# A change to a kernel

A Trainium2 kernel in Tile for eight cores. Each change is traced through the code before it is run; then its result is given, and at the end why.

## The inputs

From the reference program:

~~~python
D_MODEL = 1024
BATCH = 1
SEQ = 2048
DEPTH = 1
PLE_DIM = 256
HG_HEADS = 8
HG_KEY = 128
HG_VAL = 128
HG_KWIDTH = HG_HEADS * HG_KEY
HG_WIDTH = HG_HEADS * HG_VAL
HG_CHUNK = 64
S5_GROUP = 16
S5_WIDTH = 512
S5_GROUPS = S5_WIDTH // S5_GROUP
S5_STATE = 64
DT_MIN = 0.001
DT_MAX = 0.1
NORM_EPS = 1e-6
IN_SIZES = (HG_KWIDTH, HG_KWIDTH, HG_WIDTH, HG_WIDTH, S5_WIDTH, S5_WIDTH, D_MODEL, D_MODEL)
IN_COLS = HG_KWIDTH * 2 + HG_WIDTH * 2 + S5_WIDTH * 2 + D_MODEL * 2
kernel_name = "hybrid_hgrn2_s5_gated_block"
_drawn_inputs = setup_float32
def setup_float32(seed: int = 0) -> dict:
    key = jax.random.key(0)
    ks = jax.random.split(key, 24)
    n = lambda k, shape, scale: jax.random.normal(k, shape, jnp.float32) * scale
    L, G, N, C = DEPTH, S5_GROUPS, S5_STATE, S5_GROUP
    a_im_base = jnp.pi * jnp.arange(N, dtype=jnp.float32)
    return {
        "x": n(ks[0], (BATCH, SEQ, D_MODEL), 1.0),
        "p": n(ks[1], (DEPTH, BATCH, SEQ, PLE_DIM), 1.0),
        "norm_g": 1.0 + n(ks[2], (L, D_MODEL), 0.02),
        "w_in": n(ks[3], (L, D_MODEL, IN_COLS), D_MODEL ** -0.5),
        "hg_lb": n(ks[4], (DEPTH + 1, HG_KWIDTH), 0.1),
        "hg_norm_g": 1.0 + n(ks[5], (L, HG_WIDTH), 0.02),
        "w_o_hg": n(ks[6], (L, HG_WIDTH, D_MODEL), HG_WIDTH ** -0.5),
        "s5_a_re": -0.5 + n(ks[7], (L, G, N), 0.01),
        "s5_a_im": a_im_base[None, None, :] + n(ks[8], (L, G, N), 0.01),
        "s5_log_dt": jax.random.uniform(ks[9], (L, G), jnp.float32, math.log(DT_MIN), math.log(DT_MAX)),
        "s5_b_re": n(ks[10], (L, G, N, C), (2.0 * C) ** -0.5),
        "s5_b_im": n(ks[11], (L, G, N, C), (2.0 * C) ** -0.5),
        "s5_c_re": n(ks[12], (L, G, C, N), N ** -0.5),
        "s5_c_im": n(ks[13], (L, G, C, N), N ** -0.5),
        "s5_d": n(ks[14], (L, G, C), 1.0),
        "w_glu": n(ks[15], (L, S5_WIDTH, 2 * S5_WIDTH), S5_WIDTH ** -0.5),
        "b_glu": n(ks[16], (L, 2 * S5_WIDTH), 0.01),
        "w_o_s5": n(ks[17], (L, S5_WIDTH, D_MODEL), S5_WIDTH ** -0.5),
        "w_out": n(ks[18], (L, D_MODEL, D_MODEL), D_MODEL ** -0.5),
        "ple_norm_g": 1.0 + n(ks[19], (L, D_MODEL), 0.02),
        "w_ple": n(ks[20], (L, PLE_DIM, D_MODEL), PLE_DIM ** -0.5),
        "w_ple_gate": n(ks[21], (L, D_MODEL, D_MODEL), D_MODEL ** -0.5),
        "final_norm_g": 1.0 + n(ks[22], (D_MODEL,), 0.02),
    }
def setup_float32(seed=0):
    import zlib
    import numpy as np
    out = dict(_drawn_inputs(seed))
    spreads = {}
    factors = {'norm_g': 4.389,
     'hg_norm_g': 60.724,
     's5_a_re': 64.0,
     's5_a_im': 52.616,
     's5_log_dt': 53.472,
     's5_b_re': 64.0,
     's5_b_im': 64.0,
     's5_c_re': 64.0,
     's5_c_im': 64.0,
     'b_glu': 168.24,
     'ple_norm_g': 200.0,
     'final_norm_g': 22.472,
     'p': 3.542,
     'w_ple': 3.544,
     'w_ple_gate': 5.042}
    for name, (base, spread) in spreads.items():
        noise = np.random.default_rng([zlib.crc32(name.encode()), seed]).standard_normal(out[name].shape)
        drawn = base * np.exp(spread * noise) if base else spread * noise
        out[name] = __import__('jax').numpy.asarray(drawn.astype(out[name].dtype))
    for name, factor in factors.items():
        out[name] = (out[name] * factor).astype(out[name].dtype)
    return out
def setup_inputs():
    return {k: jnp.asarray(v).astype(jnp.bfloat16) for k, v in setup_float32(0).items()}
~~~

## The kernel

This version passes the check below.

~~~python
import math
from contextlib import ExitStack
import ml_dtypes
import numpy as np
import concourse.bass as bass
from concourse import mybir
BF = mybir.dt.bfloat16
F32 = mybir.dt.float32
U8 = mybir.dt.uint8
ALU = mybir.AluOpType
ACT = mybir.ActivationFunctionType
ds = bass.ds
AXES = ("core_a", "core_b", "hbm")
EPS = 1e-6
TWO_PI = 2.0 * math.pi
MAGIC = 12582912.0
GELU_C = math.sqrt(2.0 / math.pi)
MULT, ADD, SUB, MAX, MIN = ALU.mult, ALU.add, ALU.subtract, ALU.max, ALU.min
LOGEXP = "natural_log_exp_and_others"
CLAMP = 43.0
def input_shard_spec():
    return {
        "hg_lb": (None, AXES),
        "hg_norm_g": (None, AXES),
        "s5_a_re": (None, AXES, None),
        "s5_a_im": (None, AXES, None),
        "s5_log_dt": (None, AXES),
        "s5_b_re": (None, AXES, None, None),
        "s5_b_im": (None, AXES, None, None),
        "s5_c_re": (None, AXES, None, None),
        "s5_c_im": (None, AXES, None, None),
        "s5_d": (None, AXES, None),
    }
CF_KEEP, CF_RMASK, CF_EXPO, CF_IOT, CF_SGN, CF_N = 0, 64, 576, 592, 657, 660
def _consts(nc):
    bf = ml_dtypes.bfloat16
    cb = np.zeros((128, 256), np.float32)
    cb[:, 0:128] = np.eye(128)
    cb[:, 128:256] = 1.0
    s = np.arange(128) % 64
    t = np.arange(64)
    cf = np.zeros((128, CF_N), np.float32)
    cf[:, CF_KEEP : CF_KEEP + 64] = t[None, :] >= s[:, None]
    cf[:, CF_RMASK : CF_RMASK + 512] = np.arange(512) % 64 != 0
    cf[:, CF_EXPO : CF_EXPO + 16] = np.array([7, 6, 5, 4, 3, 2, 1, 0, 1, 2, 3, 4, 5, 6, 7, 8], np.float32)
    cf[:, CF_IOT : CF_IOT + 65] = np.arange(65)
    sg = np.ones(128, np.float32)
    sg[64:] = -1.0
    cf[:, CF_SGN] = sg
    cf[:, CF_SGN + 1] = -sg
    return nc.inline_tensor(cb.astype(bf), name="cst_b"), nc.inline_tensor(cf, name="cst_f")
def kernel(tc, ins, outs):
    nc = tc.nc
    V, G, S, T, Q = nc.vector, nc.gpsimd, nc.scalar, nc.tensor, nc.sync
    cbd, cfd = _consts(nc)
    pid = nc.partition_id()
    GROUPS = [list(range(8))]
    x = ins["x"][0]
    w_in = ins["w_in"][0].rearrange("(k p) n -> p k n", p=128)
    out = outs[0][0]
    def tt(eng, o, a, b, op):
        eng.tensor_tensor(o, a, b, op)
    def sigm(dst, src, tmp, scale=-1.0):
        S.activation(tmp, src, ACT.Exp, scale=scale)
        S.activation(tmp, tmp, ACT.Ln, bias=1.0)
        S.activation(dst, tmp, ACT.Exp, scale=-1.0)
    with ExitStack() as es:
        cp = es.enter_context(tc.sbuf_pool(name="cp", bufs=1))
        ps = es.enter_context(tc.psum_pool(name="ps", bufs=2))
        def PS(tag, shape=(128, 512), dt=F32, name=None):
            return ps.tile(list(shape), dt, name=name or tag, tag=tag)
        S.preload_act_table_set(LOGEXP)
        cb = cp.tile([128, 256], BF, name="cb")
        cf = cp.tile([128, CF_N], F32, name="cf")
        ident = cb[:, 0:128]
        ones = cb[:, 128:256]
        keep = cf[:, CF_KEEP : CF_KEEP + 64]
        rmask = cf[:, CF_RMASK : CF_RMASK + 512]
        expo = cf[:, CF_EXPO : CF_EXPO + 16]
        iot = cf[:, CF_IOT : CF_IOT + 65]
        sgn = cf[:, CF_SGN : CF_SGN + 1]
        nsgn = cf[:, CF_SGN + 1 : CF_SGN + 2]
        wh = cp.tile([128, 8, 576], BF, name="wh")
        xT = [cp.tile([128, 8, 512], BF, name=f"xT{b}", tag=f"xT{b}") for b in range(4)]
        def load_wh(dst, src, n):
            Q.dma_start(wh[:, :, dst : dst + n], w_in[:, :, ds(pid * n + src, n)])
        def load_x(b):
            Q.dma_start_transpose(xT[b][:], x[512 * b : 512 * b + 512, :])
        vg_raw = cp.tile([8, 128], BF, name="vg_raw")
        vec_raw = cp.tile([48, 128], BF, name="vec_raw")
        G.memset(vec_raw[:], 0.0)
        G.dma_start(vg_raw[:, :], ins["norm_g"][0].rearrange("(k p) -> k p", p=128))
        G.dma_start(cb[:], cbd[:, :])
        G.dma_start(vec_raw[25:27, :], ins["hg_lb"][:, :])
        G.dma_start(vec_raw[32:36, 0:64], ins["s5_a_re"][0])
        G.dma_start(vec_raw[36:40, 0:64], ins["s5_a_im"][0])
        G.dma_start(vec_raw[24:25, :], ins["hg_norm_g"][:, :])
        G.dma_start(vec_raw[8:16, :], ins["ple_norm_g"][0].rearrange("(k p) -> k p", p=128))
        G.dma_start(vec_raw[16:24, :], ins["b_glu"][0].rearrange("(k p) -> k p", p=128))
        G.dma_start(vec_raw[40:48, :], ins["final_norm_g"][:].rearrange("(k p) -> k p", p=128))
        ldt_b = cp.tile([128, 4], BF, name="ldt_b")
        G.dma_start(ldt_b[:], ins["s5_log_dt"][0].partition_broadcast(128))
        B1b = cp.tile([128, 4, 16], BF, name="B1b")
        G.dma_start(B1b[0:64], ins["s5_b_re"][0].rearrange("g n c -> n g c"))
        G.dma_start(B1b[64:128], ins["s5_b_im"][0].rearrange("g n c -> n g c"))
        Cr = cp.tile([64, 2, 128], BF, name="Cr")
        G.dma_start(Cr[:, 0, 0:64], ins["s5_c_re"][0].rearrange("g c n -> (g c) n"))
        G.dma_start(Cr[:, 0, 64:128], ins["s5_c_im"][0].rearrange("g c n -> (g c) n"))
        Db = cp.tile([128, 1], BF, name="Db")
        G.dma_start(Db[0:64, :], ins["s5_d"][0].rearrange("g (c u) -> (g c) u", u=1))
        load_wh(0, 1024, 128)
        load_x(0)
        load_wh(128, 0, 128)
        load_wh(256, 2048, 128)
        Q.dma_start(cf[:], cfd[:, :])
        load_wh(512, 4096, 64)
        load_wh(384, 3072, 128)
        for b in range(1, 4):
            load_x(b)
        pn = cp.tile([64, 4, 256], BF, name="pn")
        Q.dma_start(pn[:], ins["p"][0, 0].rearrange("(b r) d -> r b d", b=4)[ds(pid * 64, 64)])
        vec = cp.tile([128, 8], F32, name="vec")
        pv = PS("ph", (128, 64), BF, name="pv")
        T.transpose(pv[:, 0:8], vg_raw[:, :], ident[0:8, 0:8])
        V.tensor_copy(vec[:], pv[:, 0:8])
        for lo, hi in ((0, 256), (256, 576)):
            for k in range(8):
                V.tensor_scalar(wh[:, k, lo:hi], wh[:, k, lo:hi], vec[:, k : k + 1], None, MULT)
        V.tensor_copy(vec_raw[32:40, 64:128], vec_raw[32:40, 0:64])
        pv2 = PS("ph", (128, 64), BF, name="pv2")
        T.transpose(pv2[:, 0:48], vec_raw[:, :], ident[0:48, 0:48])
        vec2 = cp.tile([128, 48], F32, name="vec2")
        V.tensor_copy(vec2[:], pv2[:, 0:48])
        plg = vec2[:, 8:16]
        bglu = vec2[:, 16:24]
        hgg = vec2[:, 24:25]
        are = vec2[:, 32:36]
        aim = vec2[:, 36:40]
        fgv = vec2[:, 40:48]
        lbt = cp.tile([128, 4], F32, name="lbt")
        V.tensor_tensor(lbt[:, 0:1], vec2[:, 25:26], vec2[:, 26:27], SUB)
        V.tensor_scalar(lbt[:, 0:1], lbt[:, 0:1], 40.0, -40.0, MIN, MAX)
        S.activation(lbt[:, 1:2], lbt[:, 0:1], ACT.Exp)
        S.activation(lbt[:, 2:3], lbt[:, 0:1], ACT.Exp, scale=-1.0)
        S.activation(lbt[:, 1:3], lbt[:, 1:3], ACT.Ln, bias=1.0)
        lb = cp.tile([128, 1], F32, name="lb")
        S.activation(lb[:], lbt[:, 2:3], ACT.Exp, scale=-1.0)
        ln1mlb = cp.tile([128, 1], F32, name="ln1mlb")
        V.tensor_scalar(ln1mlb[:], lbt[:, 1:2], -1.0, None, MULT)
        epsd = cp.tile([128, 1], F32, name="epsd")
        V.memset(epsd[:], EPS)
        oTs = [cp.tile([128, 8, 64], BF, name=f"oT{b}") for b in range(4)]
        yss = [cp.tile([128, 8, 32], BF, name=f"ysr{b}") for b in range(4)]
        keep8 = cp.tile([128, 4, 64], U8, name="keep8")
        V.tensor_copy(keep8[:], keep.unsqueeze(1).to_broadcast([128, 4, 64]))
        scTs = []
        for i in range(2):
            t = cp.tile([128, 4, 128], BF, name=f"scT{i}")
            G.memset(t[:], 0.0)
            scTs.append(t)
        st = cp.tile([128, 128], F32, name="st")
        G.memset(st[:], 0.0)
        gcar = cp.tile([128, 4], F32, name="gcar")
        G.memset(gcar[:], 0.0)
        wk = es.enter_context(tc.sbuf_pool(name="wk", bufs=1))
        cd = es.enter_context(tc.sbuf_pool(name="cd", bufs=2))
        BL = [dict() for _ in range(4)]
        def stage_a(b):
            d_ = BL[b]
            X = xT[b]
            hl = wk.tile([128, 512], F32, name="hl")
            rb = wk.tile([128, 512], F32, name="rb", bufs=2)
            prb = PS("pj", name="prb")
            for q in range(4):
                sqx = wk.tile([128, 2, 512], BF, name="sqx", bufs=2)
                Xq = X[:, 2 * q : 2 * q + 2, :]
                if q % 2 == 0:
                    S.activation(sqx[:], Xq, ACT.Square)
                else:
                    tt(V, sqx[:], Xq, Xq, MULT)
                for k in range(2):
                    T.matmul(prb[:], ones, sqx[:, k, :], start=(q == 0 and k == 0), stop=(q == 3 and k == 1))
            def proj(c0, n, name):
                p = PS("pj", (n, 512), name=name)
                for k in range(8):
                    T.matmul(p[:], wh[:, k, c0 : c0 + n], X[:, k, :], start=(k == 0), stop=(k == 7))
                return p
            S.activation(hl[:], prb[:], ACT.Ln, scale=1.0 / 1024, bias=epsd[:])
            S.activation(rb[:], hl[:], ACT.Exp, scale=-0.5)
            pf = proj(0, 128, "pf")
            fs = wk.tile([128, 512], F32, name="fs")
            tt(V, fs[:], pf[:], rb[:], MULT)
            V.tensor_scalar(fs[:], fs[:], -CLAMP, None, MAX)
            e = wk.tile([128, 512], F32, name="e")
            S.activation(e[:], fs[:], ACT.Exp, scale=-1.0)
            l1 = wk.tile([128, 512], F32, name="l1")
            S.activation(l1[:], e[:], ACT.Ln, scale=lb[:], bias=1.0)
            S.activation(e[:], e[:], ACT.Ln, bias=1.0)
            tt(V, l1[:], l1[:], e[:], SUB)
            V.scalar_tensor_tensor(fs[:], hl[:], 0.5, fs[:], MULT, ADD)
            tt(G, fs[:], fs[:], e[:], ADD)
            bb = wk.tile([128, 512], F32, name="bb")
            V.tensor_tensor_scan(bb[:], rmask, l1[:], 0.0, MULT, ADD)
            b3 = bb[:].rearrange("p (n t) -> p n t", t=64)
            sc9 = wk.tile([128, 9], F32, name="sc9", bufs=2)
            tt(V, sc9[:, 1:9], b3[:, :, 63], b3[:, :, 31], SUB)
            tt(V, sc9[:, 1:8], sc9[:, 1:8], b3[:, 1:8, 31], ADD)
            V.tensor_copy(sc9[:, 0:1], b3[:, 0:1, 31])
            S.activation(sc9[:], sc9[:], ACT.Exp)
            d = l1
            V.tensor_tensor(d[:].rearrange("p (n t) -> p n t", t=64), b3, b3[:, :, 31:32].to_broadcast([128, 8, 64]), SUB)
            e1 = wk.tile([128, 512], BF, name="e1")
            S.activation(e1[:], d[:], ACT.Exp)
            tt(G, fs[:], fs[:], d[:], ADD)
            km = wk.tile([128, 512], BF, name="km", bufs=2)
            S.activation(km[:], fs[:], ACT.Exp, scale=-1.0, bias=ln1mlb[:])
            pq = proj(128, 128, "pq")
            qm = wk.tile([128, 512], BF, name="qm", bufs=2)
            tt(V, qm[:], pq[:], rb[:], MULT)
            tt(V, qm[:], qm[:], e1[:], MULT)
            piv = PS("pj", (128, 4, 128), name="piv")
            for j in range(4):
                for k in range(8):
                    T.matmul(piv[:, j, :], X[:, k, 128 * j : 128 * j + 128], wh[:, k, 256:384], start=(k == 0), stop=(k == 7))
            iv = wk.tile([128, 4, 128], BF, name="iv", bufs=2)
            S.copy(iv[:], piv[:])
            pus = proj(512, 64, "pus")
            ud = wk.tile([128, 4, 64], BF, name="ud", bufs=2)
            pu4 = pus[:].rearrange("p (n j o) -> p o j n", j=4, o=2)
            rb4 = rb[:].rearrange("p (n j o) -> p o j n", j=4, o=2)
            for o in range(2):
                V.tensor_tensor(ud[64 * o : 64 * o + 64], pu4[:, o], rb4[64 * o : 64 * o + 64, o], MULT)
            pg = proj(384, 128, "pg")
            gv = wk.tile([128, 512], BF, name="gv")
            tt(V, gv[:], pg[:], rb[:], MULT)
            sg = wk.tile([128, 512], BF, name="sg", bufs=2)
            gx = wk.tile([128, 512], F32, name="gx")
            V.tensor_scalar(gx[:], gv[:], -CLAMP, None, MAX)
            sigm(sg[:], gx[:], gx[:])
            tt(G, sg[:], sg[:], gv[:], MULT)
            xo = cd.tile([128, 8, 64], BF, name="xo", bufs=4)
            G.tensor_copy(xo[:], X[:, :, ds(pid * 64, 64)])
            uo = cd.tile([128, 8, 64], BF, name="uo", bufs=4)
            tt(G, uo[:], xo[:], vec[:].unsqueeze(2).to_broadcast([128, 8, 64]), MULT)
            tt(G, uo[:], uo[:], rb[:, ds(pid * 64, 64)].unsqueeze(1).to_broadcast([128, 8, 64]), MULT)
            d_.update(km=km, qm=qm, iv=iv, sc9=sc9, sg=sg, ud=ud, xo=xo, uo=uo)
        def stage_h(b):
            d_ = BL[b]
            km, qm, iv, sc9, sg = (d_[n] for n in ("km", "qm", "iv", "sc9", "sg"))
            pk = PS("ph", (128, 4, 128), BF, name="pk")
            for p in range(4):
                T.transpose(pk[:, p, :], km[:, 128 * p : 128 * p + 128], ident)
            kT = wk.tile([128, 4, 128], BF, name="kT")
            S.copy(kT[:], pk[:])
            psc = PS("ph", (128, 4, 128), name="psc")
            for p in range(4):
                T.matmul(psc[:, p, :], km[:, 128 * p : 128 * p + 128], qm[:, 128 * p : 128 * p + 128], start=True, stop=True)
            scT = scTs[b % 2]
            for h in range(2):
                hp = slice(64 * h, 64 * h + 64)
                V.copy_predicated(scT[hp, :, hp], keep8[hp], psc[hp, :, hp])
            U = [PS("pu", (128, 4, 128), name="U") for _ in range(2)]
            for n in range(8):
                hp = slice(64 * (n % 2), 64 * (n % 2) + 64)
                T.matmul(U[n % 2][:, n // 2, :], kT[hp, n // 2, :], iv[hp, n // 2, :], start=True, stop=True)
            Z = wk.tile([128, 9, 128], F32, name="Z")
            Ab = wk.tile([128, 8, 128], BF, name="Ab")
            V.tensor_scalar(Z[:, 0, :], st[:], sc9[:, 0:1], None, MULT)
            G.tensor_copy(Ab[:, 0, :], Z[:, 0, :])
            tt(V, Z[:, 1, :], Z[:, 0, :], U[0][:, 0, :], ADD)
            for n in range(1, 8):
                V.scalar_tensor_tensor(Z[:, n + 1, :], Z[:, n, :], sc9[:, n : n + 1], U[n % 2][:, n // 2, :], MULT, ADD)
            for lo, hi in ((1, 4), (4, 8)):
                tt(G, Ab[:, lo:hi, :], Z[:, lo:hi, :], sc9[:, lo:hi].unsqueeze(2).to_broadcast([128, hi - lo, 128]), MULT)
            V.tensor_scalar(st[:], Z[:, 8, :], sc9[:, 8:9], None, MULT)
            po = PS("ph", (128, 512), name="po")
            for p in range(4):
                c0 = 128 * p
                T.matmul(po[:, c0 : c0 + 128], iv[:, p, :], scT[:, p, :], start=True, stop=False, skip_group_check=True)
                for h in range(2):
                    n = 2 * p + h
                    T.matmul(po[:, c0 + 64 * h : c0 + 64 * h + 64], Ab[:, n, :], qm[:, 64 * n : 64 * n + 64], start=False, stop=(h == 1), skip_group_check=True)
            sq = wk.tile([128, 512], BF, name="sq")
            S.activation(sq[:], po[:], ACT.Square)
            og = wk.tile([128, 512], BF, name="og", bufs=2)
            pss = PS("pu", name="pss")
            T.matmul(pss[:], ones, sq[:], start=True, stop=True)
            rr = wk.tile([128, 512], BF, name="rr")
            lr_ = wk.tile([128, 512], F32, name="lr_", tag="gx")
            S.activation(lr_[:], pss[:], ACT.Ln, scale=1.0 / 128, bias=epsd[:])
            S.activation(rr[:], lr_[:], ACT.Exp, scale=-0.5)
            V.scalar_tensor_tensor(og[:], po[:], hgg, rr[:], MULT, MULT)
            tt(V, og[:], og[:], sg[:], MULT)
            inc = cc.remote_dma_broadcast_einops(
                oTs[b][:],
                og[:].rearrange("p (s i) -> p s i", s=8),
                remote_sem=cc.sems[3 * b],
                rearrange="R p S f -> S p R f",
            )
            cc.wait_inc(cc.sems[3 * b], inc, acquire=[oTs[b][:]])
        def stage_s(b):
            d_ = BL[b]
            ud = d_["ud"]
            pxx = PS("ph", (128, 4, 64), name="pxx")
            for g in range(4):
                for j in range(4):
                    T.matmul(pxx[:, g, :], P1[:, g, j, :], ud[:, j, :], start=(j == 0), stop=(j == 3))
            m1 = wk.tile([128, 4, 65], F32, name="m1")
            m2 = wk.tile([128, 4, 64], F32, name="m2")
            i1 = slice(1, 65)
            i0 = slice(0, 64)
            tt(V, m1[:, :, 1:65], pxx[:], CS[:, 0, :, i1], MULT)
            tt(V, m2[0:64], pxx[64:128], CS[0:64, 1, :, i1], MULT)
            tt(V, m2[64:128], pxx[0:64], CS[64:128, 1, :, i1], MULT)
            tt(G, m1[:, :, 1:65], m1[:, :, 1:65], m2[:], ADD)
            V.tensor_copy(m1[:, :, 0], gcar[:])
            gg = wk.tile([128, 4, 65], F32, name="gg")
            V.tensor_tensor_scan(gg[:].rearrange("p g m -> p (g m)"), rho[:].rearrange("p g m -> p (g m)"), m1[:].rearrange("p g m -> p (g m)"), 0.0, MULT, ADD)
            gt = wk.tile([128, 4], F32, name="gt")
            tt(V, gcar[:], gg[:, :, 64], CS[:, 0, :, 64], MULT)
            tt(V, gt[0:64], gg[64:128, :, 64], CS[64:128, 1, :, 64], MULT)
            tt(V, gt[64:128], gg[0:64, :, 64], CS[0:64, 1, :, 64], MULT)
            tt(V, gcar[:], gcar[:], gt[:], ADD)
            gc_ = wk.tile([128, 4, 64], BF, name="gc_")
            gs_ = wk.tile([128, 4, 64], BF, name="gs_")
            tt(G, gc_[:], gg[:, :, 0:64], CS[:, 0, :, i0], MULT)
            tt(G, gs_[:], gg[:, :, 0:64], CS[:, 1, :, i0], MULT)
            py = PS("ph", (128, 4, 64), name="py")
            for j in range(4):
                for jj in range(j + 1):
                    T.matmul(py[:, j, :], Tm[:, j - jj, :], ud[:, jj, :], start=(jj == 0), stop=False)
                for g in range(4):
                    T.matmul(py[:, j, :], Oz[:, g, j].rearrange(fz), gc_[:, g, :], start=False, stop=False)
                    T.matmul(py[:, j, :], Opz[:, g, j].rearrange(fz), gs_[:, g, :], start=False, stop=(g == 3))
            y = wk.tile([128, 256], F32, name="y")
            pyf = py[:].rearrange("p j m -> p (j m)")
            S.copy(y[:], pyf)
            y2 = wk.tile([128, 256], F32, name="y2")
            S.activation(y2[:], pyf, ACT.Square)
            V.tensor_scalar(y2[:], y2[:], 0.044715, 1.0, MULT, ADD)
            tt(V, y2[:], y2[:], y[:], MULT)
            V.tensor_scalar(y2[:], y2[:], 40.0, -20.0, MIN, MAX)
            sigm(y2[:], y2[:], y2[:], scale=-2.0 * GELU_C)
            yg = wk.tile([128, 8, 4, 8], BF, name="yg", bufs=2)
            V.tensor_tensor(
                yg[:].rearrange("p r j n -> p j r n"),
                y[:].rearrange("p (j r n) -> p j r n", j=4, r=8),
                y2[:].rearrange("p (j r n) -> p j r n", j=4, r=8),
                MULT,
            )
            inc = cc.remote_dma_broadcast_einops(
                yss[b][:],
                yg[:].rearrange("p r j n -> p r (j n)"),
                remote_sem=cc.sems[3 * b + 1],
                rearrange="R p S f -> S p R f",
            )
            cc.wait_inc(cc.sems[3 * b + 1], inc, acquire=[yss[b][:]])
        def stage_c(b):
            d_ = BL[b]
            uo = d_["uo"]
            sgt = cd.tile([128, 2, 8, 64], BF, name="sgt", bufs=4)
            for hh in range(2):
                p = PS("pf", (128, 8, 64), name="pgt")
                for m in range(8):
                    for k in range(8):
                        T.matmul(p[:, m, :], wgs[k // 4][:, k % 4, 1024 * hh + 128 * m : 1024 * hh + 128 * m + 128], uo[:, k, :], start=(k == 0), stop=(k == 7))
                tmp = cd.tile([128, 8, 64], F32, name="ctmp")
                V.tensor_scalar(tmp[:], p[:], -CLAMP, None, MAX)
                sigm(sgt[:, hh], tmp[:], tmp[:])
            sz = cd.tile([128, 4, 64], BF, name="sz", bufs=4)
            p = PS("pf", (128, 4, 64), name="pz")
            for m in range(4):
                for k in range(8):
                    T.matmul(p[:, m, :], wz[:, k, 128 * m : 128 * m + 128], uo[:, k, :], start=(k == 0), stop=(k == 7))
            tmp = cd.tile([128, 4, 64], F32, name="ztmp", bufs=1)
            V.tensor_scalar(tmp[:], p[:], -CLAMP, None, MAX)
            sigm(tmp[:], tmp[:], tmp[:])
            tt(V, sz[:], tmp[:], p[:], MULT)
            pt_ = PS("pf", (128, 2, 64), BF, name="ppt")
            for k in range(2):
                T.transpose(pt_[:, k, :], pn[:, b, 128 * k : 128 * k + 128], ident[0:64, 0:64])
            pT = cd.tile([128, 2, 64], BF, name="pT")
            V.tensor_copy(pT[:], pt_[:])
            pe = cd.tile([128, 8, 64], BF, name="pe", bufs=4)
            p = PS("pf", (128, 8, 64), name="ppe")
            for m in range(8):
                for k in range(2):
                    T.matmul(p[:, m, :], wple[:, k, 128 * m : 128 * m + 128], pT[:, k, :], start=(k == 0), stop=(k == 1))
            S.copy(pe[:], p[:])
            d_.update(sgt=sgt, sz=sz, pe=pe)
        def rstd_rows(sq, tag):
            p = PS(tag, (128, 64), name="pst")
            for k in range(8):
                T.matmul(p[:], ones, sq[:, k, :], start=(k == 0), stop=(k == 7))
            r = cd.tile([128, 64], F32, name="rrow")
            S.activation(r[:], p[:], ACT.Ln, scale=1.0 / 1024, bias=epsd[:])
            S.activation(r[:], r[:], ACT.Exp, scale=-0.5)
            return r
        def stage_d(b):
            d_ = BL[b]
            sgt, sz, pe, xo = (d_[n] for n in ("sgt", "sz", "pe", "xo"))
            ysP = cd.tile([128, 4, 64], BF, name="ysP")
            for c2 in range(2):
                for o in range(2):
                    V.tensor_copy(
                        ysP[64 * c2 : 64 * c2 + 64].rearrange("p k (n j o) -> p o k j n", j=4, o=2)[:, o],
                        yss[b][64 * o : 64 * o + 64].rearrange("p (k c) (j n) -> p c k j n", c=2, j=4)[:, c2],
                    )
            pab = PS("pf", (128, 8, 64), name="pab")
            for m in range(8):
                for k in range(4):
                    T.matmul(pab[:, m, :], wglu[:, k, 128 * m : 128 * m + 128], ysP[:, k, :], start=(k == 0), stop=(k == 3))
            gb = wk.tile([128, 8, 64], F32, name="gb", tag="bb")
            tt(V, gb[:], pab[:], bglu.unsqueeze(2).to_broadcast([128, 8, 64]), ADD)
            sgl = wk.tile([128, 4, 64], F32, name="sgl", tag="y" if b % 2 else "y2")
            V.tensor_scalar(sgl[:], gb[:, 4:8], -CLAMP, None, MAX)
            sigm(sgl[:], sgl[:], sgl[:])
            tt(V, sgl[:], sgl[:], sz[:], MULT)
            ys2 = cd.tile([128, 4, 64], BF, name="ys2")
            tt(V, ys2[:], gb[:, 0:4], sgl[:], MULT)
            py5 = PS("pf", (128, 8, 64), name="py5")
            for m in range(8):
                for k in range(4):
                    T.matmul(py5[:, m, :], ws5[:, k, 128 * m : 128 * m + 128], ys2[:, k, :], start=(k == 0), stop=(k == 3))
            m5 = wk.tile([128, 8, 64], BF, name="m5", tag="sg", bufs=2)
            tt(V, m5[:], py5[:], sgt[:, 1], MULT)
            pyh = PS("pj", (128, 8, 64), name="pyh")
            for m in range(8):
                for k in range(8):
                    T.matmul(pyh[:, m, :], whgs[k // 4][:, k % 4, 128 * m : 128 * m + 128], oTs[b][:, k, :], start=(k == 0), stop=(k == 7))
            mg = wk.tile([128, 8, 64], BF, name="mg", tag="qm", bufs=2)
            tt(V, mg[:], pyh[:], sgt[:, 0], MULT)
            tt(V, mg[:], mg[:], m5[:], ADD)
            pwo = PS("ph", (128, 8, 64), name="pwo")
            for m in range(8):
                for k in range(8):
                    T.matmul(pwo[:, m, :], wo[:, k, 128 * m : 128 * m + 128], mg[:, k, :], start=(k == 0), stop=(k == 7))
            h = wk.tile([128, 8, 64], F32, name="h", tag="rb", bufs=2)
            tt(V, h[:], pwo[:], xo[:], ADD)
            hg = wk.tile([128, 8, 64], BF, name="hg", tag="km", bufs=2)
            tt(V, hg[:], h[:], plg.unsqueeze(2).to_broadcast([128, 8, 64]), MULT)
            sqh = wk.tile([128, 8, 64], BF, name="sqh", tag="og", bufs=2)
            S.activation(sqh[:], h[:], ACT.Square)
            r1 = rstd_rows(sqh, "pu")
            pga = PS("pj", (128, 8, 64), name="pga")
            for m in range(8):
                for k in range(8):
                    T.matmul(pga[:, m, :], wpg[:, k, 128 * m : 128 * m + 128], hg[:, k, :], start=(k == 0), stop=(k == 7))
            tmp = cd.tile([128, 8, 64], F32, name="gtmp", tag="ctmp")
            tt(V, tmp[:], pga[:], r1[:].unsqueeze(1).to_broadcast([128, 8, 64]), MULT)
            V.tensor_scalar(tmp[:], tmp[:], -CLAMP, None, MAX)
            sigm(tmp[:], tmp[:], tmp[:])
            tt(G, tmp[:], tmp[:], pe[:], MULT)
            tt(V, h[:], h[:], tmp[:], ADD)
            S.activation(sqh[:], h[:], ACT.Square)
            r2 = rstd_rows(sqh, "pu")
            tt(V, h[:], h[:], r2[:].unsqueeze(1).to_broadcast([128, 8, 64]), MULT)
            oc_ = wk.tile([128, 8, 64], BF, name="oc_", tag="iv", bufs=2)
            tt(V, oc_[:], h[:], fgv.unsqueeze(2).to_broadcast([128, 8, 64]), MULT)
            pot = PS("ph", (64, 8, 128), BF, name="pot")
            for k in range(8):
                T.transpose(pot[:, k, :], oc_[:, k, :], ident)
            orow = wk.tile([64, 1024], BF, name="orow", tag="hl" if b % 2 else "fs")
            S.copy(orow[:], pot[:].rearrange("p k d -> p (k d)"))
            inc = cc.remote_dma_broadcast_einops(gath[b], orow[:], remote_sem=cc.sems[3 * b + 2], repeat="R p f -> S R p f")
            cc.wait_inc(cc.sems[3 * b + 2], inc, acquire=[gath[b]])
            Q.dma_start(out[512 * b : 512 * b + 512, :].rearrange("(r i) d -> r i d", i=64), gath[b])
        stage_a(0)
        sps = ExitStack()
        sp = sps.enter_context(tc.sbuf_pool(name="sp", bufs=1))
        dt_ = sp.tile([128, 4], F32, name="dt_")
        S.activation(dt_[:], ldt_b[:], ACT.Exp)
        adt = sp.tile([128, 4], F32, name="adt")
        th = sp.tile([128, 4], F32, name="th")
        tt(V, adt[:], are, dt_[:], MULT)
        tt(V, th[:], aim, dt_[:], MULT)
        def reduce_angle(t, tmp):
            V.tensor_scalar(tmp, t, 1.0 / TWO_PI, MAGIC, MULT, ADD)
            V.tensor_scalar(tmp, tmp, MAGIC, -TWO_PI, SUB, MULT)
            V.tensor_tensor(t, t, tmp, ADD)
            V.tensor_scalar(t, t, 3.1415925, -3.1415925, MIN, MAX)
        pw = sp.tile([128, 4, 16], F32, name="pw")
        SC = cp.tile([128, 648], F32, name="SC")
        ang = SC[:, 0:128].rearrange("p (a g k) -> p a g k", a=2, g=4)
        CS = SC[:, 128:648].rearrange("p (a g k) -> p a g k", a=2, g=4)
        angt = sp.tile([128, 2, 4, 16], F32, name="angt")
        eb = expo.unsqueeze(1).to_broadcast([128, 4, 16])
        tt(V, pw[:], eb, adt[:].unsqueeze(2).to_broadcast([128, 4, 16]), MULT)
        tt(V, ang[:, 1], eb, th[:].unsqueeze(2).to_broadcast([128, 4, 16]), MULT)
        V.tensor_scalar(ang[:, 0], ang[:, 1], math.pi / 2, None, ADD)
        fl = "p a g k -> p (a g k)"
        reduce_angle(ang.rearrange(fl), angt[:].rearrange(fl))
        th8 = sp.tile([128, 4], F32, name="th8")
        th8t = sp.tile([128, 4], F32, name="th8t")
        V.tensor_scalar(th8[:], th[:], 8.0, None, MULT)
        reduce_angle(th8[:], th8t[:])
        cst = sp.tile([128, 2, 4, 65], F32, name="cst")
        tt(V, CS[:, 1], iot.unsqueeze(1).to_broadcast([128, 4, 65]), th8[:].unsqueeze(2).to_broadcast([128, 4, 65]), MULT)
        V.tensor_scalar(CS[:, 0], CS[:, 1], math.pi / 2, None, ADD)
        reduce_angle(CS.rearrange(fl), cst[:].rearrange(fl))
        rho = cp.tile([128, 4, 65], F32, name="rho")
        r8 = sp.tile([128, 4], F32, name="r8")
        S.activation(r8[:], adt[:], ACT.Exp, scale=8.0)
        S.activation(pw[:], pw[:], ACT.Exp)
        S.activation(SC[:], SC[:], ACT.Sin)
        tc.keep_in_program_order(S.preload_act_table_set(LOGEXP))
        G.tensor_scalar(CS[:, 1], CS[:, 1], sgn, 1.0, MULT, MULT)
        G.memset(rho[:], 0.0)
        G.tensor_copy(rho[:, :, 1:65], r8[:].unsqueeze(2).to_broadcast([128, 4, 64]))
        tt(V, ang[:, 0], ang[:, 0], pw[:], MULT)
        tt(V, ang[:, 1], ang[:, 1], pw[:], MULT)
        pr, pi = ang[:, 0], ang[:, 1]
        lr, li = ang[:, 0, :, 8], ang[:, 1, :, 8]
        sm = sp.tile([128, 8, 4], F32, name="sm")
        nr, den, sr, si, t0 = (sm[:, i] for i in range(5))
        V.tensor_scalar(nr, lr, -1.0, None, ADD)
        tt(V, den, are, are, MULT)
        tt(V, t0, aim, aim, MULT)
        tt(V, den, den, t0, ADD)
        V.reciprocal(den, den)
        tt(V, sr, nr, are, MULT)
        tt(V, t0, li, aim, MULT)
        tt(V, sr, sr, t0, ADD)
        tt(V, sr, sr, den, MULT)
        tt(V, si, li, are, MULT)
        tt(V, t0, nr, aim, MULT)
        tt(V, si, si, t0, SUB)
        tt(V, si, si, den, MULT)
        B1 = sp.tile([128, 4, 16], F32, name="B1")
        B2 = sp.tile([128, 4, 16], F32, name="B2")
        V.tensor_copy(B1[:], B1b[:])
        V.tensor_scalar(B2[0:64], B1b[64:128], -1.0, None, MULT)
        V.tensor_copy(B2[64:128], B1b[0:64])
        sm3 = lambda a: a.unsqueeze(2).to_broadcast([128, 4, 16])
        BB1 = sp.tile([128, 4, 16], F32, name="BB1")
        BB2 = sp.tile([128, 4, 16], F32, name="BB2")
        bt = sp.tile([128, 4, 16], F32, name="bt")
        tt(V, BB1[:], B1[:], sm3(sr), MULT)
        tt(V, bt[:], B2[:], sm3(si), MULT)
        tt(V, BB1[:], BB1[:], bt[:], ADD)
        tt(V, BB2[:], B2[:], sm3(sr), MULT)
        tt(V, bt[:], B1[:], sm3(si), MULT)
        tt(V, BB2[:], BB2[:], bt[:], SUB)
        C1 = sp.tile([128, 4, 16], F32, name="C1")
        C2 = sp.tile([128, 4, 16], F32, name="C2")
        V.tensor_copy(Cr[:, 1, 0:64], Cr[:, 0, 64:128])
        V.tensor_copy(Cr[:, 1, 64:128], Cr[:, 0, 0:64])
        V.tensor_copy(Db[64:128, :], Db[0:64, :])
        pc = PS("ph", (128, 2, 64), BF, name="pc")
        T.transpose(pc[:, 0, :], Cr[:, 0, :], ident[0:64, 0:64])
        T.transpose(pc[:, 1, :], Cr[:, 1, :], ident[0:64, 0:64])
        gc = "p g c -> p (g c)"
        V.tensor_scalar(C1[:].rearrange(gc), pc[:, 0, :], sgn, None, MULT)
        V.tensor_scalar(C2[:].rearrange(gc), pc[:, 1, :], -1.0, None, MULT)
        C1s = sp.tile([128, 4, 16], F32, name="C1s")
        C2s = sp.tile([128, 4, 16], F32, name="C2s")
        V.tensor_copy(C1s[:].rearrange(gc), pc[:, 0, :])
        V.tensor_scalar(C2s[:].rearrange(gc), pc[:, 1, :], nsgn, None, MULT)
        def outer(o, pwr, m):
            for g in range(4):
                V.tensor_tensor(
                    o[:, g],
                    pwr[:, g].unsqueeze(2).to_broadcast([128, 8, 16]),
                    m[:, g].unsqueeze(1).to_broadcast([128, 8, 16]),
                    MULT,
                )
        Wzt = cp.tile([128, 2560], BF, name="Wzt", tag="wz")
        Wz = Wzt[:, 0:2048].rearrange("p (g j o h c) -> p g j o h c", g=4, j=4, o=2, h=4)
        Wz0 = Wzt[:, 2048:2560].rearrange("p (g o h c) -> p g o h c", g=4, o=2, h=4)
        Oz = cp.tile([128, 4, 4, 2, 4, 16], BF, name="Oz")
        Opz = cp.tile([128, 4, 4, 2, 4, 16], BF, name="Opz")
        Cz = sp.tile([128, 4, 4, 16], BF, name="Cz")
        for t in (Wzt, Oz, Opz, Cz):
            G.memset(t[:], 0.0)
        oab = cp.tile([128, 2, 4, 8, 16], F32, name="oab", tag="wg0")
        oa, ob = oab[:, 0], oab[:, 1]
        def place(dst, a, b, op):
            for g in range(4):
                V.tensor_tensor(
                    dst[:, g, :, :, g, :].rearrange("p j o c -> p (j o) c"),
                    a[:, g],
                    b[:, g],
                    op,
                )
        outer(oa, pr[:, :, 0:8], BB1)
        outer(ob, pi[:, :, 0:8], BB2)
        place(Wz, oa, ob, ADD)
        for g in range(4):
            V.tensor_copy(Wz0[:, g, 0, g, :], Wz[:, g, 3, 1, g, :])
            V.tensor_copy(Cz[:, g, g, :], C1[:, g])
        outer(oa, pr[:, :, 8:16], C1)
        outer(ob, pi[:, :, 8:16], C2)
        place(Oz, oa, ob, ADD)
        outer(oa, pr[:, :, 8:16], C2s)
        outer(ob, pi[:, :, 8:16], C1s)
        place(Opz, oa, ob, SUB)
        P1 = cp.tile([128, 4, 4, 128], BF, name="P1")
        for g in range(4):
            pp = PS("ph", (128, 4, 128), BF, name="pp")
            for j in range(4):
                T.transpose(pp[:, j, :], Wz[:, g, j].rearrange("p o g c -> p (o g c)"), ident)
            V.tensor_copy(P1[:, g], pp[:])
        Tm = cp.tile([128, 4, 128], BF, name="Tm")
        pt = PS("ph", (128, 4, 128), F32, name="pt")
        fz = "p o g c -> p (o g c)"
        for g in range(4):
            T.matmul(pt[:, 0, 0:64], Wz0[:, g].rearrange(fz), Cz[:, g].rearrange(gc), start=(g == 0), stop=(g == 3))
        for g in range(4):
            T.matmul(pt[:, 0, 64:128], Wz[:, g, 3].rearrange(fz), Cz[:, g].rearrange(gc), start=(g == 0), stop=(g == 3))
        for dlt in range(1, 4):
            for g in range(4):
                T.matmul(pt[:, dlt, :], Wz[:, g, 3].rearrange(fz), Oz[:, g, dlt - 1].rearrange(fz), start=(g == 0), stop=(g == 3))
        Df = sp.tile([128, 1], F32, name="Df")
        V.tensor_copy(Df[:], Db[:])
        dgt = sp.tile([128, 128], F32, name="dgt")
        V.tensor_scalar(dgt[:], ident, Df[:], None, MULT)
        V.tensor_tensor(Tm[:, 0, :], pt[:, 0, :], dgt[:], ADD)
        V.tensor_copy(Tm[:, 1:4, :], pt[:, 1:4, :])
        sps.close()
        wgs = []
        for i in range(2):
            t = cp.tile([128, 4, 2048], BF, name=f"wg{i}", tag=f"wg{i}")
            for q in range(2):
                Q.dma_start(t[:, 2 * q : 2 * q + 2, :], w_in[:, 4 * i + 2 * q : 4 * i + 2 * q + 2, 5120:7168])
            wgs.append(t)
        wz = cp.tile([128, 8, 512], BF, name="wz", tag="wz")
        Q.dma_start(wz[:], w_in[:, :, 4608:5120])
        wple = cp.tile([128, 2, 1024], BF, name="wple")
        Q.dma_start(wple[:], ins["w_ple"][0].rearrange("(k p) n -> p k n", p=128))
        stage_a(1)
        V.tensor_copy(yss[0][:, 0, 0:8], xT[3][:, 0, 0:8])
        gath = nc.dram_tensor("gath", [4, 8, 64, 1024], BF, kind="Internal")
        cc = es.enter_context(
            tc.collective(
                replica_groups=GROUPS,
                shared_outs=[t[:] for t in oTs] + [t[:] for t in yss] + [gath[:, :, :, :]],
                sems=12,
            )
        )
        stage_h(0)
        stage_s(0)
        stage_a(2)
        stage_h(1)
        stage_s(1)
        stage_a(3)
        whgs = []
        for i in range(2):
            t = cp.tile([128, 4, 1024], BF, name=f"whg{i}", tag=f"xT{i}")
            Q.dma_start(t[:], ins["w_o_hg"][0][512 * i : 512 * i + 512].rearrange("(k p) n -> p k n", p=128))
            whgs.append(t)
        stage_h(2)
        stage_s(2)
        stage_h(3)
        stage_s(3)
        for b in range(4):
            stage_c(b)
        wglu = cp.tile([128, 4, 1024], BF, name="wglu", tag="xT2")
        Q.dma_start(wglu[:], ins["w_glu"][0].rearrange("(k p) n -> p k n", p=128))
        ws5 = cp.tile([128, 4, 1024], BF, name="ws5", tag="xT3")
        Q.dma_start(ws5[:], ins["w_o_s5"][0].rearrange("(k p) n -> p k n", p=128))
        wo = cp.tile([128, 8, 1024], BF, name="wo", tag="wg0")
        wpg = cp.tile([128, 8, 1024], BF, name="wpg", tag="wg1")
        for t, n in ((wo, "w_out"), (wpg, "w_ple_gate")):
            for q in range(2):
                Q.dma_start(t[:, 4 * q : 4 * q + 4], ins[n][0][512 * q : 512 * q + 512].rearrange("(k p) n -> p k n", p=128))
        for b in range(4):
            stage_d(b)
~~~

## The check

Each version is built for the chip and then run in the instruction-level simulator with its race detector on. The run must end, and the outputs must be finite and agree with the reference within bounds. A version can fail by a data race, a semaphore race, a deadlock, NaN or inf, wrong values, a read of memory that it has not written, or a refusal by the build. The simulator fills memory that was never written with NaN and refuses most reads of bytes that still belong to an earlier tile. Tile gives a tile its slot at its first write; tiles of one tag take their slots in the order in which the code first writes them, while other ready work may be reordered; a deadlock over slots is found when the kernel is built.

## Change 1, to the kernel above

~~~diff
--- before.py
+++ after.py
@@ -60,8 +60,15 @@
     out = outs[0][0]
     def tt(eng, o, a, b, op):
         eng.tensor_tensor(o, a, b, op)
-    def sigm(dst, src, tmp, scale=-1.0):
-        S.activation(tmp, src, ACT.Exp, scale=scale)
+    def sigm(dst, src, tmp, scale=-1.0, clamp=True):
+        if clamp == "act":
+            S.activation(tmp, src, ACT.Relu, bias=cl[:])
+            S.activation(tmp, tmp, ACT.Exp, scale=scale, bias=cl[:])
+        else:
+            if clamp:
+                V.tensor_scalar(tmp, src, -CLAMP, None, MAX)
+                src = tmp
+            S.activation(tmp, src, ACT.Exp, scale=scale)
         S.activation(tmp, tmp, ACT.Ln, bias=1.0)
         S.activation(dst, tmp, ACT.Exp, scale=-1.0)
     with ExitStack() as es:
@@ -69,7 +76,6 @@
         ps = es.enter_context(tc.psum_pool(name="ps", bufs=2))
         def PS(tag, shape=(128, 512), dt=F32, name=None):
             return ps.tile(list(shape), dt, name=name or tag, tag=tag)
-        S.preload_act_table_set(LOGEXP)
         cb = cp.tile([128, 256], BF, name="cb")
         cf = cp.tile([128, CF_N], F32, name="cf")
         ident = cb[:, 0:128]
@@ -88,16 +94,15 @@
             Q.dma_start_transpose(xT[b][:], x[512 * b : 512 * b + 512, :])
         vg_raw = cp.tile([8, 128], BF, name="vg_raw")
         vec_raw = cp.tile([48, 128], BF, name="vec_raw")
+        S.dma_start(vg_raw[:, :], ins["norm_g"][0].rearrange("(k p) -> k p", p=128))
+        S.dma_start(cb[:], cbd[:, :])
+        S.preload_act_table_set(LOGEXP)
+        cl = cp.tile([128, 1], F32, name="cl")
+        V.memset(cl[:], CLAMP)
         G.memset(vec_raw[:], 0.0)
-        G.dma_start(vg_raw[:, :], ins["norm_g"][0].rearrange("(k p) -> k p", p=128))
-        G.dma_start(cb[:], cbd[:, :])
         G.dma_start(vec_raw[25:27, :], ins["hg_lb"][:, :])
         G.dma_start(vec_raw[32:36, 0:64], ins["s5_a_re"][0])
         G.dma_start(vec_raw[36:40, 0:64], ins["s5_a_im"][0])
-        G.dma_start(vec_raw[24:25, :], ins["hg_norm_g"][:, :])
-        G.dma_start(vec_raw[8:16, :], ins["ple_norm_g"][0].rearrange("(k p) -> k p", p=128))
-        G.dma_start(vec_raw[16:24, :], ins["b_glu"][0].rearrange("(k p) -> k p", p=128))
-        G.dma_start(vec_raw[40:48, :], ins["final_norm_g"][:].rearrange("(k p) -> k p", p=128))
         ldt_b = cp.tile([128, 4], BF, name="ldt_b")
         G.dma_start(ldt_b[:], ins["s5_log_dt"][0].partition_broadcast(128))
         B1b = cp.tile([128, 4, 16], BF, name="B1b")
@@ -108,8 +113,12 @@
         G.dma_start(Cr[:, 0, 64:128], ins["s5_c_im"][0].rearrange("g c n -> (g c) n"))
         Db = cp.tile([128, 1], BF, name="Db")
         G.dma_start(Db[0:64, :], ins["s5_d"][0].rearrange("g (c u) -> (g c) u", u=1))
+        G.dma_start(vec_raw[24:25, :], ins["hg_norm_g"][:, :])
+        G.dma_start(vec_raw[8:16, :], ins["ple_norm_g"][0].rearrange("(k p) -> k p", p=128))
+        G.dma_start(vec_raw[16:24, :], ins["b_glu"][0].rearrange("(k p) -> k p", p=128))
+        G.dma_start(vec_raw[40:48, :], ins["final_norm_g"][:].rearrange("(k p) -> k p", p=128))
+        load_x(0)
         load_wh(0, 1024, 128)
-        load_x(0)
         load_wh(128, 0, 128)
         load_wh(256, 2048, 128)
         Q.dma_start(cf[:], cfd[:, :])
@@ -174,7 +183,7 @@
             for q in range(4):
                 sqx = wk.tile([128, 2, 512], BF, name="sqx", bufs=2)
                 Xq = X[:, 2 * q : 2 * q + 2, :]
-                if q % 2 == 0:
+                if b > 0 or q % 2 == 0:
                     S.activation(sqx[:], Xq, ACT.Square)
                 else:
                     tt(V, sqx[:], Xq, Xq, MULT)
@@ -211,13 +220,13 @@
             V.tensor_tensor(d[:].rearrange("p (n t) -> p n t", t=64), b3, b3[:, :, 31:32].to_broadcast([128, 8, 64]), SUB)
             e1 = wk.tile([128, 512], BF, name="e1")
             S.activation(e1[:], d[:], ACT.Exp)
+            tt(G, e1[:], e1[:], rb[:], MULT)
             tt(G, fs[:], fs[:], d[:], ADD)
             km = wk.tile([128, 512], BF, name="km", bufs=2)
             S.activation(km[:], fs[:], ACT.Exp, scale=-1.0, bias=ln1mlb[:])
             pq = proj(128, 128, "pq")
             qm = wk.tile([128, 512], BF, name="qm", bufs=2)
-            tt(V, qm[:], pq[:], rb[:], MULT)
-            tt(V, qm[:], qm[:], e1[:], MULT)
+            tt(V, qm[:], pq[:], e1[:], MULT)
             piv = PS("pj", (128, 4, 128), name="piv")
             for j in range(4):
                 for k in range(8):
@@ -235,8 +244,7 @@
             tt(V, gv[:], pg[:], rb[:], MULT)
             sg = wk.tile([128, 512], BF, name="sg", bufs=2)
             gx = wk.tile([128, 512], F32, name="gx")
-            V.tensor_scalar(gx[:], gv[:], -CLAMP, None, MAX)
-            sigm(sg[:], gx[:], gx[:])
+            sigm(sg[:], gv[:], gx[:])
             tt(G, sg[:], sg[:], gv[:], MULT)
             xo = cd.tile([128, 8, 64], BF, name="xo", bufs=4)
             G.tensor_copy(xo[:], X[:, :, ds(pid * 64, 64)])
@@ -340,7 +348,7 @@
             V.tensor_scalar(y2[:], y2[:], 0.044715, 1.0, MULT, ADD)
             tt(V, y2[:], y2[:], y[:], MULT)
             V.tensor_scalar(y2[:], y2[:], 40.0, -20.0, MIN, MAX)
-            sigm(y2[:], y2[:], y2[:], scale=-2.0 * GELU_C)
+            sigm(y2[:], y2[:], y2[:], scale=-2.0 * GELU_C, clamp=False)
             yg = wk.tile([128, 8, 4, 8], BF, name="yg", bufs=2)
             V.tensor_tensor(
                 yg[:].rearrange("p r j n -> p j r n"),
@@ -365,16 +373,14 @@
                     for k in range(8):
                         T.matmul(p[:, m, :], wgs[k // 4][:, k % 4, 1024 * hh + 128 * m : 1024 * hh + 128 * m + 128], uo[:, k, :], start=(k == 0), stop=(k == 7))
                 tmp = cd.tile([128, 8, 64], F32, name="ctmp")
-                V.tensor_scalar(tmp[:], p[:], -CLAMP, None, MAX)
-                sigm(sgt[:, hh], tmp[:], tmp[:])
+                sigm(sgt[:, hh], p[:], tmp[:], clamp="act")
             sz = cd.tile([128, 4, 64], BF, name="sz", bufs=4)
             p = PS("pf", (128, 4, 64), name="pz")
             for m in range(4):
                 for k in range(8):
                     T.matmul(p[:, m, :], wz[:, k, 128 * m : 128 * m + 128], uo[:, k, :], start=(k == 0), stop=(k == 7))
             tmp = cd.tile([128, 4, 64], F32, name="ztmp", bufs=1)
-            V.tensor_scalar(tmp[:], p[:], -CLAMP, None, MAX)
-            sigm(tmp[:], tmp[:], tmp[:])
+            sigm(tmp[:], p[:], tmp[:])
             tt(V, sz[:], tmp[:], p[:], MULT)
             pt_ = PS("pf", (128, 2, 64), BF, name="ppt")
             for k in range(2):
@@ -396,9 +402,9 @@
             S.activation(r[:], p[:], ACT.Ln, scale=1.0 / 1024, bias=epsd[:])
             S.activation(r[:], r[:], ACT.Exp, scale=-0.5)
             return r
-        def stage_d(b):
+        def stage_d1(b):
             d_ = BL[b]
-            sgt, sz, pe, xo = (d_[n] for n in ("sgt", "sz", "pe", "xo"))
+            sgt, sz = (d_[n] for n in ("sgt", "sz"))
             ysP = cd.tile([128, 4, 64], BF, name="ysP")
             for c2 in range(2):
                 for o in range(2):
@@ -413,8 +419,7 @@
             gb = wk.tile([128, 8, 64], F32, name="gb", tag="bb")
             tt(V, gb[:], pab[:], bglu.unsqueeze(2).to_broadcast([128, 8, 64]), ADD)
             sgl = wk.tile([128, 4, 64], F32, name="sgl", tag="y" if b % 2 else "y2")
-            V.tensor_scalar(sgl[:], gb[:, 4:8], -CLAMP, None, MAX)
-            sigm(sgl[:], sgl[:], sgl[:])
+            sigm(sgl[:], gb[:, 4:8], sgl[:])
             tt(V, sgl[:], sgl[:], sz[:], MULT)
             ys2 = cd.tile([128, 4, 64], BF, name="ys2")
             tt(V, ys2[:], gb[:, 0:4], sgl[:], MULT)
@@ -424,6 +429,10 @@
                     T.matmul(py5[:, m, :], ws5[:, k, 128 * m : 128 * m + 128], ys2[:, k, :], start=(k == 0), stop=(k == 3))
             m5 = wk.tile([128, 8, 64], BF, name="m5", tag="sg", bufs=2)
             tt(V, m5[:], py5[:], sgt[:, 1], MULT)
+            d_["m5"] = m5
+        def stage_d2(b):
+            d_ = BL[b]
+            sgt, xo, m5 = (d_[n] for n in ("sgt", "xo", "m5"))
             pyh = PS("pj", (128, 8, 64), name="pyh")
             for m in range(8):
                 for k in range(8):
@@ -442,13 +451,16 @@
             sqh = wk.tile([128, 8, 64], BF, name="sqh", tag="og", bufs=2)
             S.activation(sqh[:], h[:], ACT.Square)
             r1 = rstd_rows(sqh, "pu")
+            d_.update(h=h, hg=hg, sqh=sqh, r1=r1)
+        def stage_d3(b):
+            d_ = BL[b]
+            h, hg, sqh, r1, pe = (d_[n] for n in ("h", "hg", "sqh", "r1", "pe"))
             pga = PS("pj", (128, 8, 64), name="pga")
             for m in range(8):
                 for k in range(8):
                     T.matmul(pga[:, m, :], wpg[:, k, 128 * m : 128 * m + 128], hg[:, k, :], start=(k == 0), stop=(k == 7))
             tmp = cd.tile([128, 8, 64], F32, name="gtmp", tag="ctmp")
             tt(V, tmp[:], pga[:], r1[:].unsqueeze(1).to_broadcast([128, 8, 64]), MULT)
-            V.tensor_scalar(tmp[:], tmp[:], -CLAMP, None, MAX)
             sigm(tmp[:], tmp[:], tmp[:])
             tt(G, tmp[:], tmp[:], pe[:], MULT)
             tt(V, h[:], h[:], tmp[:], ADD)
@@ -663,5 +675,6 @@
         for t, n in ((wo, "w_out"), (wpg, "w_ple_gate")):
             for q in range(2):
                 Q.dma_start(t[:, 4 * q : 4 * q + 4], ins[n][0][512 * q : 512 * q + 512].rearrange("(k p) n -> p k n", p=128))
-        for b in range(4):
-            stage_d(b)
+        D1, D2, D3 = stage_d1, stage_d2, stage_d3
+        for fn, b in ((D1, 0), (D1, 1), (D2, 0), (D1, 2), (D2, 1), (D3, 0), (D1, 3), (D2, 2), (D3, 1), (D2, 3), (D3, 2), (D3, 3)):
+            fn(b)
~~~

### Trace

1. The hunks, in order.
 - `sigm` gains `clamp`. The value "act" uses Relu and Exp with bias `cl[:]`, and True puts the `MAX` inside.
 - `preload_act_table_set` moves below two DMAs, and `vg_raw` and `cb` move from the G queue to the S queue.
 - New tile `cl` [128,1] F32, set by V.
 - Four `vec_raw` loads move later on G, and `load_x(0)` goes ahead of `load_wh(0, ...)`.
 - `sqx` squares run on S for b > 0.
 - `e1` is multiplied by `rb` on G, and `qm` becomes one product.
 - Call sites of `sigm` change in stages a, s, c and d.
 - `stage_d` splits into three functions run in an interleaved order. Tags touched are `sg`, `qm`, `rb`, `km`, `og`, `rrow`, `ctmp`, `bb`, `y`/`y2`, `iv`, `hl`/`fs`, `ysP`, `ys2`, and PSUM `pf`, `pj`, `ph`, `pu`.

2. Is the "act" form the same function? `S.activation(tmp, src, ACT.Relu, bias=cl[:])` gives r = max(p + 43, 0). Then Exp of -r + 43 is exp(-max(p, -43)).
 - At p = -100, r = 0 and the value is exp(43), about 4.7e18, the same top as before.
 - At p = 2, r = 45 and the value is exp(-2). The sum near 45 rounds by about 2e-6, far below bf16 for `sgt`.
 - At p = 200, exp(-200) underflows to 0, Ln(1) = 0 and the result is 1.

 The only "act" caller is `sgt`, with the default scale -1, so the shift cancels.

3. Who writes `cl` before the first read? `V.memset(cl[:], CLAMP)` fills all 128 partitions at the top. The name is a local of `kernel`, bound before any call of `sigm`, so the closure finds it. S reads `p[:]` from PSUM and `cl` as a [128,1] pointer. The Trainium skill's ScalarE page gives bias as an immediate or a per-partition pointer and puts relu in every table set, so no switch away from exp/ln is forced. In the second instruction `tmp` is input and output with identical patterns. No objection remains here.

4. Do the other callers keep their clamp?
 - Stage a: `sigm(sg[:], gv[:], gx[:])` writes gx = max(gv, -43), then `src = tmp`. The removed line did the same.
 - `sz`: `sigm(tmp[:], p[:], tmp[:])`, followed by `tt(V, sz[:], tmp[:], p[:], MULT)`. p still holds the projection, because only tmp is overwritten.
 - `sgl`: source `gb[:, 4:8]`, target sgl, as before.
 - `gtmp`: the clamp is in place.
 - GELU: `clamp=False`, with `y2` already held in [-20, 20] by `MIN, MAX` (40.0 and -20.0 give [-20, 40]). The exponent at -20 is about 32.

 The range in the GELU item is [-20, 40], not [-20, 20]. At 40 the exponent is about -64, still finite.

5. Early loads. `G.memset(vec_raw[:], 0.0)` still precedes every `vec_raw` DMA in the code. The four moved loads still precede `T.transpose(pv2[:, 0:48], vec_raw[:, :], ...)`, so Tile orders all of them. `vg_raw` and `cb` are written whole by S DMAs, and `pv` waits on both. Casting is not involved, as `cbd` and `norm_g` are bf16, so the hardware path is legal. Do two plain S DMAs beside the Q transposes corrupt? The Trainium skill's DMA page confines that hazard to two transposing streams and says that a transpose next to ordinary DMAs needs nothing. All transposes stay on Q.

6. The preload. No activation is written before the new position; the first in code is `lbt`'s Exp, after `pv2`. The later preload inside `keep_in_program_order` is untouched. This place is clean.

7. `sqx` for b > 0 alternates nothing and uses S four times with `bufs=2`. Each tile is released by its two matmuls into `prb`, whose start and stop flags are unchanged.

8. `e1`: `tt(G, e1[:], e1[:], rb[:], MULT)` follows the Exp that writes it. `rb` is SBUF F32, written long before, so G touches no PSUM. Then qm = pq·(e1·rb), where it was (pq·rb)·e1. Both round twice to bf16, so the error is comparable. `e1` has one slot, released by the `qm` product, before stage_a of the next block writes it. The read of `pq` in PSUM by V is a single PSUM input.

9. Does the split hand over every name? D1 unpacks sgt and sz, and stores m5. D2 unpacks sgt, xo and m5, and stores h, hg, sqh and r1. D3 unpacks those and pe. Stage c stores sgt, sz and pe; stage a stores xo. The order D1 before D2 before D3 holds for each b.

10. Slots over D1 0, D1 1, D2 0, D1 2, D2 1, D3 0, D1 3, D2 2, D3 1, D2 3, D3 2, D3 3.
 - `sg` (2): m5_0 and m5_1 live; D2 0 reads m5_0, then m5_2 arrives. D2 1 reads m5_1, then m5_3 arrives. At most two are live.
 - `rb` (2), h: h_0, h_1; D3 0 ends h_0 before D2 2 writes h_2; D3 1 ends h_1 before h_3.
 - `km` and `og` follow the same pattern for hg and sqh. D3's second Square rewrites sqh within its own slot.
 - `qm`: mg lives within one D2.

11. `rrow` (2) holds both r1 and r2, which deserves suspicion. First writes run r1_0, r1_1, r2_0, r1_2, r2_1, r1_3, r2_2, r2_3.
 - r2_0: r1_0 has been read by the gtmp product, so its slot is free.
 - r1_2 in D2 2: r1_1 is still live, but r2_0 was read in D3 0, so one slot is free.
 - r2_1: r1_1 is consumed first in D3 1, and r1_2 stays live.
 - r1_3: r2_1 is done; r1_2 and r1_3 are live.
 - r2_2: follows the read of r1_2. r2_3 follows likewise.

 Would strict rotation bite? It would give r1_2 the slot of r1_1, still unread. Slots are taken from a free pool, so the slot freed by r2_0 serves, and no cycle forms.

12. Single-slot tags: `bb` (gb) and `y`/`y2` (sgl) live within one D1. `hl`/`fs` (orow) live within one D3, with D3 in order 0 to 3. `ctmp`, `iv`, `ysP` and `ys2` are local to one call.

13. PSUM: pab and py5 on `pf`, pyh and pga on `pj`, pwo and pot on `ph`, and pst on `pu` are each evacuated in the function that writes them. None crosses a call boundary, and the eight banks are unchanged.

14. Semaphores: D1 2 and D1 3 read `yss[b]` earlier relative to the D3 gathers, but every `cc.wait_inc` for `3 * b + 1` stands in stage_s, all earlier. The gathers keep order 0 to 3 with separate `3 * b + 2`. No remote wait depends on a later local send.

15. Space: `cl` adds 32 padded bytes at most. The main tiles come to about 201400 bytes and the temporary `sp` pool to some 6500, against about 208 KiB. The remainder is close to 5 KiB and the growth does not approach it.

16. Weighing: no fault was found. The riskiest new access is r1_2's first write in `rrow` with r1_1 live, closed by `tt(V, h[:], h[:], r2[:]...)` of D3 0, which frees r2_0. A pass is expected, with slot handling in the interleaved order as the residual doubt.

Verdict before the run: it passes the check (chance of passing: 87 in 100).

### Result

The version passed the check.

## Why change 1 passed

A near version produced NaN or inf:

~~~text
concourse.bass_interp.WorkerFailure: Worker process crashed during simulation: 1 (exit code 1), 3 (exit code 1), 5 (exit code 1), 6 (exit code 1), 7 (exit code 1), 8 (exit code 1)
Worker 1 raised bass_rust.NonfiniteError: dt.float32@gtmp_3039_set:[[512, 128], [1, 512]]_acted has 30298 nonfinite elements, 46.2310791015625%
(The other workers' errors are in this exception's `raised`, and on stderr.)
~~~

From that version to this one:

~~~diff
--- before.py
+++ after.py
@@ -19,5 +19,4 @@
 LOGEXP = "natural_log_exp_and_others"
 CLAMP = 43.0
-EMAX = 1e18
 def input_shard_spec():
     return {
@@ -63,7 +62,12 @@
         eng.tensor_tensor(o, a, b, op)
     def sigm(dst, src, tmp, scale=-1.0, clamp=True):
-        S.activation(tmp, src, ACT.Exp, scale=scale)
-        if clamp:
-            V.tensor_scalar(tmp, tmp, EMAX, None, MIN)
+        if clamp == "act":
+            S.activation(tmp, src, ACT.Relu, bias=cl[:])
+            S.activation(tmp, tmp, ACT.Exp, scale=scale, bias=cl[:])
+        else:
+            if clamp:
+                V.tensor_scalar(tmp, src, -CLAMP, None, MAX)
+                src = tmp
+            S.activation(tmp, src, ACT.Exp, scale=scale)
         S.activation(tmp, tmp, ACT.Ln, bias=1.0)
         S.activation(dst, tmp, ACT.Exp, scale=-1.0)
@@ -94,4 +98,6 @@
         S.dma_start(cb[:], cbd[:, :])
         S.preload_act_table_set(LOGEXP)
+        cl = cp.tile([128, 1], F32, name="cl")
+        V.memset(cl[:], CLAMP)
         G.memset(vec_raw[:], 0.0)
         G.dma_start(vec_raw[25:27, :], ins["hg_lb"][:, :])
@@ -368,5 +374,5 @@
                         T.matmul(p[:, m, :], wgs[k // 4][:, k % 4, 1024 * hh + 128 * m : 1024 * hh + 128 * m + 128], uo[:, k, :], start=(k == 0), stop=(k == 7))
                 tmp = cd.tile([128, 8, 64], F32, name="ctmp")
-                sigm(sgt[:, hh], p[:], tmp[:])
+                sigm(sgt[:, hh], p[:], tmp[:], clamp="act")
             sz = cd.tile([128, 4, 64], BF, name="sz", bufs=4)
             p = PS("pf", (128, 4, 64), name="pz")
~~~

The place most likely to break is the first Exp inside `sigm`. In D3, `gtmp` is `pga` times `r1`, with `hg` scaled by `ple_norm_g` (factor 200.0) and `w_ple_gate` by 5.042, so strongly negative values are common. The keeping lines are `V.tensor_scalar(tmp, src, -CLAMP, None, MAX)` and `src = tmp`. The argument of Exp is then at most 43, so Exp stays at or below about 4.7e18, Ln gives about 43 and the last Exp about 2e-19.

The near version ran `S.activation(tmp, src, ACT.Exp, scale=scale)` first and `V.tensor_scalar(tmp, tmp, EMAX, None, MIN)` after it. fp32 Exp overflows above about 88.7. Its message counts 30298 nonfinite elements in `gtmp`, 30298 of 128 × 512 = 65536, or 46.23 percent, in a result marked `_acted`. That points to the Exp output, before MIN could act.

The deciding rule comes from the check and the message: a nonfinite value on the way fails, even where a later MIN would remove it. The "act" branch also bounds first: Relu of p + 43, then Exp of 43 minus that.

What the near version would give on a chip was not run.

The trace in hindsight. The forecast was right. Step 4 decided it: it finds the clamp ahead of Exp at each caller with `clamp=True`, `gtmp` included, and step 2 does so for "act". Step 4 does not say how far `gtmp` reaches; the near version's message shows it. Step 16 ranks `rrow` as the riskiest place instead, a sound check that was not the live danger.

The `rrow` order of step 11, the slots of step 10 and the space of step 15 (201440 + 6528 bytes with each tile padded to 32, about 4,900 left) all recount. Step 4 corrects its own range to [-20, 40].

The pass settles that the `rrow` order of step 11 forms no deadlock and that the space suffices; it does not by itself tell a free pool from a rotation. No step rested on left-out lines.

To carry over. When a change moves or rewrites a clamp around an Exp in a sigmoid built from Exp and Ln, check at every caller that the bound acts on the argument before Exp; a cap on the result comes too late for a check that rejects nonfinite intermediates.
